# A change to a kernel

A Trainium2 kernel in Tile. Each change is traced through the code before it is run; then its result is given, and at the end why.

## The inputs

From the reference program:

~~~python
D_MODEL = 1024
BATCH = 1
SEQ = 256
DEPTH = 1
N_META = 16
EPS = 1e-6
BLOCK = 128
D_RNN = D_MODEL
RG_BLOCKS = 8
RG_BS = D_RNN // RG_BLOCKS
CONV_W = 4
RG_C = 8.0
MLA_HEADS = 16
Q_LORA = 384
KV_LORA = 256
QK_NOPE = 64
QK_ROPE = 32
V_DIM = 64
ROPE_BASE = 10000.0
PEER_HEADS = 8
PEER_NKEYS = 128
PEER_EXPERTS = PEER_NKEYS * PEER_NKEYS
PEER_QDIM = 256
PEER_TOPK = 16
IN_SIZES = (D_RNN, D_RNN, Q_LORA, KV_LORA, QK_ROPE, D_MODEL, D_MODEL)
IN_SPLITS = tuple(int(s) for s in np.cumsum(IN_SIZES)[:-1])
D_IN = int(sum(IN_SIZES))
DEPTH_2 = 2
N_A_LAYERS = DEPTH_2 // 2
N_B_LAYERS = DEPTH_2 - N_A_LAYERS
HEAD_DIM = 64
SB_HEADS = D_MODEL // HEAD_DIM
SWA_Q_HEADS = D_MODEL // HEAD_DIM
SWA_KV_HEADS = 4
SWA_GROUP = SWA_Q_HEADS // SWA_KV_HEADS
WINDOW = 128
Q_BLOCK = 128
D_FF = 2816
ROPE_THETA = 10000.0
RMS_EPS = 1e-6
FFN_RES_SCALE = 0.5
_drawn_inputs = setup_inputs
def setup_inputs(seed=0):
    out = dict(first_inputs(seed))
    for name, value in second_inputs(seed + 1).items():
        if name != "x":
            out[name + "_2"] = value
    return out
def setup_inputs(seed=0):
    import zlib
    import numpy as np
    out = dict(_drawn_inputs(seed))
    spreads = {}
    factors = {'norm1_g': 3.878,
     'rg_ba': 8.0,
     'rg_bx': 7.241,
     'q_norm_g': 7.607,
     'kv_norm_g': 7.747,
     'final_g': 4.714,
     'ffn1_norm_2': 4.788,
     'mix_norm_2': 3.901,
     'ffn2_norm_2': 5.967,
     'kv_norm_2': 8.0,
     'swa_sinks_2': 53.056,
     'final_norm_2': 8.289}
    for name, (base, spread) in spreads.items():
        noise = np.random.default_rng([zlib.crc32(name.encode()), seed]).standard_normal(out[name].shape)
        drawn = base * np.exp(spread * noise) if base else spread * noise
        out[name] = __import__('jax').numpy.asarray(drawn.astype(out[name].dtype))
    for name, factor in factors.items():
        out[name] = (out[name] * factor).astype(out[name].dtype)
    return out
~~~

## The kernel

This version passes the check below. Parts that the changes do not touch are left out, as marked.

~~~python
from contextlib import ExitStack
import numpy as np
import concourse.bass as bass
import concourse.tile as tile
from concourse import mybir
F32 = mybir.dt.float32
F32R = mybir.dt.float32r
U32 = mybir.dt.uint32
AF = mybir.ActivationFunctionType
OP = mybir.AluOpType
AX = mybir.AxisListType
PSUM = bass.MemoryType.PSUM
D = 1024
KB = 8
NM = 16
S = 256
T = NM + S
EPS = 1e-6
NEG = -1e30
HEADS = 16
# ... lines 21 to 32 stand in the diff
               ("kvn", 2), ("norm2", 8), ("f10", 8), ("mix0", 8), ("f20", 8), ("kvn2", 8), ("f11", 8),
               ("mix1", 8), ("f21", 8), ("tiny", 1)):
    PV[_n] = (_off, _w)
    _off += _w
# ... lines 37 to 43 stand in the diff
C1 = {}
_off = 0
for _n, _w in (("csq", 256), ("mask", T)):
    C1[_n] = (_off, _w)
    _off += _w
NC1 = _off
C2 = {}
_off = 0
for _n, _w in (("tri", 128), ("smask", 128), ("perm", 128), ("cos", 256), ("sin", 256), ("mask", 384)):
# ... lines 53 to 76 stand in the diff
    def g(self, n, k=None):
        o, w = PV[n]
        return self.pv[:, o:o + w] if k is None else self.pv[:, o + k:o + k + 1]
# ... lines 80 to 111 stand in the diff
        self.pump(i)
        self.ci += 1
# ... lines 114 to 120 stand in the diff
    def lin_b(self, ps, w, c0, xT, nk, n0, n1):
        self.lin_bs([(ps, w)], c0, xT, nk, n0, n1)
    def lin_bs(self, pairs, c0, xT, nk, n0, n1, ks=None):
        mm = self.nc.tensor.matmul
        xhi, xlo = xT
        for k in ks or range(nk):
            s = slice(c0 + k * 128, c0 + (k + 1) * 128)
            for ps, (whi, wlo) in pairs:
                mm(ps, whi[:, s], xhi[:, k, n0:n1], start=(k == 0), stop=False)
                mm(ps, whi[:, s], xlo[:, k, n0:n1], start=False, stop=False)
                mm(ps, wlo[:, s], xhi[:, k, n0:n1], start=False, stop=(k == nk - 1))
    def row_a(self, acc, w, xT, k, first, last):
        mm = self.nc.tensor.matmul
        whi, wlo = w
        xhi, xlo = xT
        for tb in range(2):
            t = slice(tb * 128, (tb + 1) * 128)
            for h in range(2):
                mm(acc[tb * 2 + h], xhi[:, k, t], whi[:, h * 512:(h + 1) * 512], start=first, stop=False)
            for h in range(2):
                mm(acc[tb * 2 + h], xhi[:, k, t], wlo[:, h * 512:(h + 1) * 512], start=False, stop=False)
            for h in range(2):
                mm(acc[tb * 2 + h], xlo[:, k, t], whi[:, h * 512:(h + 1) * 512], start=False, stop=last)
    def acc4(self):
        return [self.ps.tile([128, 512], F32, name="acc", tag="acc") for _ in range(4)]
    def bank(self, n=512, p=128):
        t = self.ps.tile([128, 512], F32, name="b", tag="b")
        return t[:p, :n]
    def split(self, hi, lo, src, scale=None):
        nc = self.nc
        if scale is None:
            nc.scalar.activation(hi, src, AF.Copy)
            nc.vector.tensor_sub(out=lo, in0=src, in1=hi.bitcast(F32))
        else:
            nc.scalar.activation(hi, src, AF.Identity, scale=scale)
            nc.vector.scalar_tensor_tensor(lo, src, scale, hi.bitcast(F32), op0=OP.mult, op1=OP.subtract)
    def tail(self, acc, rows):
        mm = self.nc.tensor.matmul
        n = len(rows)
        for i in range(4):
            t = slice((i // 2) * 128, (i // 2) * 128 + 128)
            c = slice((i % 2) * 512, (i % 2) * 512 + 512)
            for j, ((whi, wlo), (xhi, xlo), k) in enumerate(rows):
                mm(acc[i], xhi[:, k, t], whi[:, c], start=False, stop=False)
                mm(acc[i], xhi[:, k, t], wlo[:, c], start=False, stop=False)
                mm(acc[i], xlo[:, k, t], whi[:, c], start=False, stop=j == n - 1)
    def rstd(self, r, a, b, p=128):
        nc = self.nc
        nc.gpsimd.tensor_scalar(r, a, b, EPS, op0=OP.add, op1=OP.add)
        nc.gpsimd.tensor_tensor(out=r, in0=r, in1=self.c("half")[:p, 0:1], op=OP.pow)
    def diag(self, pool, r, tb):
        d = pool.tile([128, 128], F32, name=f"dg{tb}", bufs=1)
        self.nc.vector.tensor_scalar(d, self.ident, r, None, op0=OP.mult)
        return d
    def residual(self, pool, h, acc, scale, final=None, ahead=False):
# ... lines 176 to 181 left out
        dg = []
        for tb in range(2):
            q, t, r1, r12 = (r[:, 2 * i + tb:2 * i + tb + 1] for i in range(4))
            for i in (2 * tb, 2 * tb + 1):
# ... lines 186 to 191 left out
                if final:
                    hg, g = final
                    nc.vector.tensor_mul(out=hg[i], in0=h[:, tb, s], in1=g[i % 2])
                    nc.scalar.activation(acc[i], hg[i], AF.Square, scale=1.0 / 32, accum_out=s2[:, i:i + 1])
                if i == 2:
                    self.losplits(self.li)
                    dg.append(self.diag(pool, r[:, 6:7], 0))
            a, b = slice(2 * tb, 2 * tb + 1), slice(2 * tb + 1, 2 * tb + 2)
            if final:
                nc.gpsimd.tensor_scalar(q, ss[:, a], ss[:, b], EPS, op0=OP.add, op1=OP.add)
                nc.gpsimd.tensor_add(out=t, in0=s2[:, a], in1=s2[:, b])
                nc.gpsimd.tensor_scalar(t, q, EPS, t, op0=OP.mult, op1=OP.add)
                nc.gpsimd.tensor_tensor(out=r12, in0=t, in1=self.c("half")[:, 0:1], op=OP.pow)
            else:
                self.rstd(r12, ss[:, a], ss[:, b])
        dg.append(self.diag(pool, r[:, 7:8], 1))
        if ahead:
            self.pump(self.ci, 1)
            self.losplits(self.ci + 1)
        return dg, r
    def to_T(self, outs, x, dg, by_k=False):
        nc = self.nc
        bk = [self.ps.tile([128, 512], F32, name=n, tag=n) for n in ("b", "b", "acc", "acc", "acc", "acc")]
        p = [bk[k][:, :S] if k < 6 else bk[k - 2][:, S:2 * S] for k in range(KB)]
        order = [(tb, k) for tb in range(2) for k in range(KB)]
        for tb, k in sorted(order, key=lambda o: o[::-1]) if by_k else order:
            xb = x[2 * tb + k // 4][:, (k % 4) * 128:(k % 4 + 1) * 128]
            nc.tensor.matmul(p[k][:, tb * 128:tb * 128 + 128], xb, dg[tb], start=True, stop=True)
        def out(hi, lo, gain):
            for k in range(KB):
                self.split(hi[:, k, :], lo[:, k, :], p[k], gain[:, k:k + 1])
        (hi, lo), gain = outs[0]
        out(hi, lo, gain)
# ... lines 225 to 228 left out
    def bcast(self, dst, src, n):
        self.nc.scalar.dma_start(out=dst, in_=bass.AP(tensor=src.tensor, offset=src.offset, ap=[[0, 128], [1, n]]))
    def plan_block1(self):
        A, p = self.A, self.plan
        for i in range(22):
            p.append(A["w_in"][i])
        for i in range(2):
            p.append(A["w_v"][i])
        for i in range(8):
            p.append(A["w_qk"][i])
            p.append(A["w_in"][22 + 2 * i])
            p.append(A["w_in"][23 + 2 * i])
        for n in ("w_attn_out", "w_rnn_out"):
            for i in range(8):
                p.append(A[n][i])
        for k in range(8):
            p.append(A["w_out"][k * 128:(k + 1) * 128, :])
    def block1(self, h, spool):
        nc, tc, A = self.nc, self.tc, self.A
        mm = nc.tensor.matmul
        with ExitStack() as ctx:
# ... lines 250 to 255 stand in the diff
            def T1(name, shape, dt=F32):
                n = shape[0] * shape[1]
                t = big.tile([128, KB * T], dt, name=name, tag="t8")[:, :n]
                return t.rearrange("p (a b) -> p a b", b=shape[1])
            def W1(n=T):
# ... lines 261 to 263 left out
            nc.sync.dma_start(out=self.cst, in_=A["cst"])
# ... lines 265 to 267 left out
            self.prefetch(-2)
            c1 = one.tile([128, NC1], F32, name="c1")
# ... lines 270 to 274 left out
            self.prefetch(0)
# ... lines 276 to 285 left out
            hs = self.halves(h)
            def sums(i, x, acc, dve):
                c = sq[:x.shape[0], i // 2, (i % 2) * 512:(i % 2) * 512 + 512]
                if dve:
                    nc.vector.scalar_tensor_tensor(c, x, 1.0 / 1024, x, op0=OP.mult, op1=OP.mult, accum_out=acc)
                else:
                    nc.scalar.activation(c, x, AF.Square, scale=1.0 / 32, accum_out=acc)
            for i in range(2):
                sums(i, hm[:, i * 512:i * 512 + 512], ss[:16, 4 + i:5 + i], i)
            self.rstd(rm, ss[:16, 4:5], ss[:16, 5:6], 16)
            nc.vector.tensor_scalar(dm, self.ident[:16, :16], rm, None, op0=OP.mult)
            pm = self.bank(128)
            for k in range(KB):
                mm(pm[:, k * 16:k * 16 + 16], hm[:, k * 128:k * 128 + 128], dm, start=True, stop=True)
            for i in range(4):
                sums(i, hs[i], ss[:, i:i + 1], i % 2)
                if i % 2:
                    self.rstd(r[:, i // 2:i // 2 + 1], ss[:, i - 1:i], ss[:, i:i + 1])
            dg = [self.diag(sm, r[:, tb:tb + 1], tb) for tb in range(2)]
            n1m = W1(128).rearrange("p (a b) -> p a b", b=16)
            nc.vector.tensor_tensor(out=n1m, in0=pm.rearrange("p (a b) -> p a b", b=16),
                                    in1=g1[:, :, None].to_broadcast([128, KB, 16]), op=OP.mult)
# ... lines 308 to 316 left out
            CB = ((ckv, 2, 256, T, self.g("kvn"), ckvT, ((0, 128), (128, 128), (256, 16))),
# ... lines 318 to 334 left out
                nc.gpsimd.tensor_tensor(out=cs, in0=cs, in1=self.c("half")[:, 0:1].to_broadcast([128, 5]), op=OP.pow)
# ... lines 336 to 344 left out
            def cnorm2mm(ds):
                ps = []
# ... lines 347 to 353 left out
            def cnorm3(i, p):
                src, nb, n, width, gain, dst, tbs = CB[i]
# ... lines 356 to 361 left out
            def cnorm4(i, ys):
                hi, lo = CB[i][5]
# ... lines 364 to 396 left out
            for c in range(KB):
# ... lines 398 to 405 left out
                elif c == 3:
                    cp = cnorm2mm(ds)
# ... lines 408 to 431 left out
            for hf in range(2):
                whi, wlo = self.chunk()
# ... lines 434 to 475 left out
            def rnn_scan(c):
                u = W1()
                nc.gpsimd.tensor_mul(out=u, in0=rr[:, c, :], in1=iy[:, c, :])
                hs = W1()
# ... lines 480 to 483 left out
            st = {}
# ... lines 485 to 495 left out
                p = self.ps.tile([128, 512], F32, name="acc", tag="acc")[:, :T]
# ... lines 497 to 505 left out
                p = self.ps.tile([128, 512], F32, name="acc", tag="acc")
# ... lines 507 to 537 left out
            def pv(hh):
# ... lines 539 to 541 left out
                if hh % 2 == 0:
                    st["o"] = self.ps.tile([128, 512], F32, name="acc", tag="acc")
# ... lines 544 to 580 left out
            ya = [self.ps.tile([128, 512], F32, name="acc", tag="acc")[:, :S] for _ in range(2)]
            ya = list(zip(ya, self.chunks(2)))
# ... lines 583 to 591 left out
            for c in range(KB):
                if c < 2:
                    p = ya[c][0]
                else:
                    p = self.bank(S)
                    self.lin_b(p, self.chunk(), 0, oT, KB, 0, S)
# ... lines 598 to 601 left out
                self.split(hrT[0][:, c, :], hrT[1][:, c, :], gel[:, c, :])
                nc.vector.tensor_mul(out=sg[1][:, c, :], in0=p, in1=sg[1][:, c, :])
            mT = (T8("mhi", F32R, S), T8("mlo", F32R, S))
            for c in range(KB):
                p = self.bank(S)
                self.lin_b(p, self.chunk(), 0, hrT, KB, 0, S)
# ... lines 608 to 610 left out
                self.split(mT[0][:, c, :], mT[1][:, c, :], t)
            acc = self.acc4()
            for k in range(KB - 3):
                self.row_a(acc, self.chunk(), mT, k, k == 0, False)
            self.tail(acc, [(w, mT, KB - 3 + i) for i, w in enumerate(self.chunks(3))])
            return self.residual(spool, h, acc, 1.0, ahead=True)[0]
# ... lines 617 to 623 stand in the diff
            p.append(A["peer_wq"][2 * hd + 1])
# ... lines 625 to 631 stand in the diff
            p.append(V[b * 128:(b + 1) * 128, :])
# ... lines 633 to 662 stand in the diff
                if hd == 0:
                    self.lin_bs(list(zip(ps, self.chunks(2))), 0, x2T, KB, 0, S)
# ... lines 665 to 674 stand in the diff
                        c = tb * 256 + j * 128
                        mm(p[:, c:c + 128], qs[j][:, tb * 128:(tb + 1) * 128], keys[:, j, :], start=True, stop=True)
                nc.scalar.activation(s.rearrange("p a b -> p (a b)"), p, AF.Copy)
                units += [unit(hd, s, (0,)), unit(hd, s, (1,))] if hd == 0 else [unit(hd, s, (0, 1))]
            def top16(vals, idx, src, scr):
                nc.vector.max(out=vals[:, 0:8], in_=src)
                nc.vector.max_index(out=idx[:, 0:8], in_max=vals[:, 0:8], in_values=src)
                nc.vector.match_replace(out=scr, in_to_replace=vals[:, 0:8], in_values=src, imm_value=-3e38)
                yield
# ... lines 684 to 756 stand in the diff
                    if cur[0] is None:
                        if not units:
                            return
                        cur[0] = units.pop(0)
                    if next(cur[0], "end") == "end":
                        cur[0] = None
            u, owed = 0, 0.0
            for hd in range(8):
                query(hd, units)
                owed += 2 * PACE
                for _ in range(QB):
                    ublock(u)
                    u += 1
# ... lines 770 to 776 stand in the diff
                topk_step(int(owed))
# ... lines 778 to 813 stand in the diff
            rows = []
            for i, w in enumerate(self.chunks(3)):
# ... lines 816 to 822 stand in the diff
            hs = self.halves(h)
            for tb in range(2):
                q, r1 = r[:, tb:tb + 1], r[:, 4 + tb:5 + tb]
                nc.gpsimd.tensor_tensor(out=r1, in0=q, in1=self.c("half")[:, 0:1], op=OP.pow)
                for i in (2 * tb, 2 * tb + 1):
                    nc.gpsimd.tensor_scalar(hs[i], hg[i], r1, 1.0, op0=OP.mult, op1=OP.mult)
            return xT
    def plan_ffn(self, l, f):
        A, p = self.A, self.plan
        wi, wo = A[f"ffn{f}_in"][l], A[f"ffn{f}_out"][l]
        for j in range(NF):
            p.append(wi[2 * j])
            p.append(wi[2 * j + 1])
            if 2 <= j < NF - 1:
                p.append(wo[(j - 2) * 128:(j - 1) * 128, :])
        for j in range(NF - 3, NF):
            p.append(wo[j * 128:(j + 1) * 128, :])
    def plan_block2(self):
        A, p = self.A, self.plan
        self.b2 = len(p)
        self.plan_ffn(0, 1)
        for k in range(8):
            p.append(A["sb_v"][k])
        for c in range(8):
            p.append(A["sb_qk"][c])
            p.append(A["sb_qk"][8 + c])
        for k in range(8):
            p.append(A["sb_o"][k * 128:(k + 1) * 128, :])
        self.plan_ffn(0, 2)
        for i in range(2):
            p.append(A["kv_k"][i])
        for i in range(2):
            p.append(A["kv_v"][i])
        self.plan_ffn(1, 1)
        for i in range(8):
            p.append(A["swa_q"][i])
        for k in range(8):
            p.append(A["swa_o"][k])
        self.plan_ffn(1, 2)
    def xT(self, pool, tag="x"):
        return tuple(pool.tile([128, KB, S], F32R, name=tag + n) for n in ("hi", "lo"))
    def ffn(self, sm, h, xT):
        nc = self.nc
        acc = None
        hT = {}
        for j in range(NF):
            pg, pu = self.bank(S), self.bank(S)
            if j == 0:
                self.lin_bs(list(zip((pg, pu), self.chunks(2))), 0, xT, KB, 0, S)
            else:
                self.lin_b(pg, self.chunk(), 0, xT, KB, 0, S)
                self.lin_b(pu, self.chunk(), 0, xT, KB, 0, S)
# ... lines 875 to 877 left out
            hi = sm.tile([128, 1, S], F32R, name="fhi", bufs=4)
            lo = sm.tile([128, 1, S], F32R, name="flo", bufs=4)
# ... lines 880 to 888 left out
        acc = self.acc4()
# ... lines 890 to 894 left out
    def stick(self, pool, sm, xT, cc):
        nc = self.nc
        mm = nc.tensor.matmul
        v = pool.tile([128, 2, D], F32, name="sbv")
        oT = self.xT(pool, "o")
        acc = self.acc4()
# ... lines 901 to 908 left out
        NG = 4
        qk, Z, E, LB = {}, {}, {}, {}
        def X(c):
# ... lines 912 to 922 left out
                p = self.ps.tile([128, 512], F32, name="acc", tag="acc")[:, :384]
# ... lines 924 to 999 left out
    def shared_kv(self, sm, xT, cc, kT, v, more):
        nc = self.nc
        mm = nc.tensor.matmul
        ts = []
        ps = [self.bank(S), self.bank(S)]
# ... lines 1005 to 1010 left out
        ps = [self.bank(S), self.bank(S)]
        for i in range(2):
            whi, wlo = self.chunk()
# ... lines 1014 to 1021 left out
        for tb in range(2):
# ... lines 1023 to 1025 left out
    def swa(self, pool, sm, xT, cc, kT, v, sinks):
        nc = self.nc
        mm = nc.tensor.matmul
        oT = self.xT(pool, "o")
        st = {}
        RNG = ((0, 0, 128), (1, 128, 384))
        def X(*cs):
            ps = [self.bank(S) for _ in cs]
            ws = self.chunks(2) if len(cs) == 2 else [self.chunk()]
            self.lin_bs(list(zip(ps, ws)), 0, xT, KB, 0, S)
            for c, p in zip(cs, ps):
                st["t", c] = sm.tile([128, S], F32, name="rt")
# ... lines 1038 to 1051 left out
        def score(i):
            c, half = divmod(i, 2)
# ... lines 1054 to 1073 left out
        def weights(i):
# ... lines 1075 to 1077 left out
            for j, c0, c1 in RNG:
                nc.vector.tensor_scalar(s[:, c0:c1], s[:, c0:c1], mx[:, 4 + j:5 + j], None, op0=OP.mult)
        def transp(i):
            s, mx = st.pop(("s", i))
            p = self.bank(384)
            for j in range(3):
                nc.tensor.transpose(p[:, j * 128:(j + 1) * 128], s[:, j * 128:(j + 1) * 128], self.ident)
            pt = sm.tile([128, 384], F32, name="e", bufs=12)
            nc.scalar.activation(pt, p, AF.Copy)
            st["p", i] = pt
        def pv(c):
            tag = "acc" if c < KB - 3 else "b"
            po = self.ps.tile([128, 512], F32, name=tag, tag=tag)
            for half in range(2):
                grp = 2 * (c // 4) + half
                pt = st.pop(("p", 2 * c + half))
                vc = slice(grp * 64, grp * 64 + 64)
                o = po[half * 64:half * 64 + 64, :S]
                mm(o, v[:, 0, vc], pt[:, 0:256], start=True, stop=False)
                mm(o[:, 128:256], v[:, 1, vc], pt[:, 256:384], start=False, stop=True)
            self.split(oT[0][:, c, :], oT[1][:, c, :], po[:, :S])
        rows = self.out_proj(oT)
        FILL = {KB - 1: (1, 1), KB: (1, 1), KB + 1: (1, 0)}
        for c in range(KB + 3):
# ... lines 1102 to 1106 left out
            if c == 0:
                X(0, 1)
            elif c + 1 < KB:
                X(c + 1)
# ... lines 1111 to 1116 left out
            for _ in range(before):
# ... lines 1118 to 1124 left out
            for _ in range(after):
                next(rows)
            if c < KB:
                R1(c)
        return next(rows)
    def block2(self, h, out, xT):
# ... lines 1131 to 1142 stand in the diff
            nc.gpsimd.dma_start(out=c2, in_=A["c2"])
            cc = {n: c2[:, o:o + w] for n, (o, w) in C2.items()}
            sinks = one.tile([128, HEADS], F32, name="sinks")
            self.bcast(sinks, A["sinks"], HEADS)
            kT = one.tile([128, 2, S], F32, name="swk")
            v = one.tile([128, 2, 256], F32, name="swv")
            def norm(acc, scale, *gains):
                dg, _ = self.residual(sm, h, acc, scale)
                outs = [(self.xT((self.xs, pool)[i], "xo"[i]), self.g(g)) for i, g in enumerate(gains)]
                more = self.to_T(outs, self.halves(h), dg)
# ... lines 1153 to 1164 left out
            self.bcast(gain, A["final_norm"], D)
# ... lines 1166 to 1168 left out
            for i in range(4):
                tb, s = i // 2, slice((i % 2) * 512, (i % 2) * 512 + 512)
                nc.vector.scalar_tensor_tensor(h[:, tb, s], acc[i], 0.5, h[:, tb, s], op0=OP.mult, op1=OP.add)
                nc.scalar.activation(acc[i], h[:, tb, s], AF.Square, scale=1.0 / 32, accum_out=ss[:, i:i + 1])
                nc.vector.tensor_mul(out=hg[:, tb, s], in0=h[:, tb, s], in1=gain[:, s])
# ... lines 1174 to 1177 left out
                nc.scalar.activation(hg[:, tb, :512], hg[:, tb, :512], AF.Copy, scale=r)
                nc.sync.dma_start(out=out[tb * 128:(tb + 1) * 128, :512], in_=hg[:, tb, :512])
                nc.vector.tensor_scalar(hg[:, tb, 512:], hg[:, tb, 512:], r, None, op0=OP.mult)
                nc.scalar.dma_start(out=out[tb * 128:(tb + 1) * 128, 512:], in_=hg[:, tb, 512:])
def build(ctx, tc, A):
    net = Net(ctx, tc, A)
    net.plan_block1()
    net.plan_peer()
    net.plan_block2()
    ctx.enter_context(tc.manual_schedule())
# ... lines 1188 to 1198 stand in the diff
    return np.ascontiguousarray(w.reshape(k // 128, 128, n // 128, 128).transpose(2, 1, 0, 3).reshape(n // 128, 128, k))
def _cols(v):
    return np.asarray(v).reshape(-1, 128).T
def layouts(I):
    f = np.float32
    I = {k: np.asarray(v) for k, v in I.items()}
# ... lines 1205 to 1223 left out
    L["keys1"], L["keys2"] = (np.ascontiguousarray(I[n][0].T) for n in ("peer_keys1", "peer_keys2"))
    L["peer_u"] = np.ascontiguousarray(I["peer_u"][0].reshape(128, 128, 8, 128).transpose(0, 3, 2, 1).reshape(128, 128, 1024))
    L["peer_v"] = I["peer_v"][0]
    for n in (1, 2):
        wi = I[f"ffn{n}_w_in_2"]
        L[f"ffn{n}_in"] = np.stack([_blk(np.stack([w[:, :FF].reshape(D, NF, 128), w[:, FF:].reshape(D, NF, 128)], 2)
# ... lines 1230 to 1238 left out
    order = np.array([(2 * (c // 4) + half) * 4 + c % 4 for c in range(8) for half in range(2)])
    L["swa_q"] = _blk(I["swa_w_q_2"][0].reshape(D, 16, 64)[:, order].reshape(D, D))
    L["swa_o"] = np.ascontiguousarray(I["swa_w_o_2"][0].reshape(16, 64, D)[order].reshape(8, 128, D))
    L["final_g"], L["final_norm"], L["sinks"] = I["final_g"], I["final_norm_2"], I["swa_sinks_2"].reshape(-1)
    pv = dict(norm1=I["norm1_g"], convw=I["conv_w"], convb=I["conv_b"], ba=I["rg_ba"], bx=I["rg_bx"],
              lam=I["rg_lambda"], qn=I["q_norm_g"], kvn=I["kv_norm_g"], norm2=I["norm2_g"],
              f10=I["ffn1_norm_2"][0], mix0=I["mix_norm_2"][0], f20=I["ffn2_norm_2"][0], kvn2=I["kv_norm_2"],
              f11=I["ffn1_norm_2"][1], mix1=I["mix_norm_2"][1], f21=I["ffn2_norm_2"][1])
# ... lines 1247 to 1254 stand in the diff
    cos, sin = np.cos(ang), np.sin(ang)
    cos2, sin2 = np.concatenate([cos, cos]), np.concatenate([-sin, sin])
    zz = np.zeros((64, T), f)
    causal = np.where(i[None, :] <= i[:, None], f(0), f(NEG))
    c1 = dict(csq=np.concatenate([np.ones((64, S), f), cos2[:, NM:], sin2[:, NM:]]),
              mask=np.concatenate([np.zeros((128, 144), f), causal], 1))
    L["krot"] = np.concatenate([np.concatenate([zz, cos2, cos2]), np.concatenate([zz, sin2, sin2])], 1)
    L["c1"] = np.ascontiguousarray(np.concatenate([c1[n] for n in C1], 1))
    inv = np.power(f(10000.0), -np.arange(32, dtype=f) / f(32))
    ang = np.arange(S, dtype=f)[None, :] * inv[:, None]
    cos, sin = np.cos(ang), np.sin(ang)
    perm = np.zeros((128, 128), f)
    perm[i, (i // 64) * 64 + (i % 64 + 32) % 64] = 1
    c2 = dict(tri=(i[:, None] > i[None, :]).astype(f), smask=(i[:, None] < i[None, :]).astype(f), perm=perm,
# ... lines 1269 to 1272 left out
def kernel(**inputs):
    import concourse.bacc as bacc
    from concourse.bass_utils import run_bass_kernel_spmd
    arrays = layouts(inputs)
    nc = bacc.Bacc("TRN2", target_bir_lowering=False, num_devices=1)
    A = {n: nc.dram_tensor(n, a.shape, mybir.dt.from_np(a.dtype), kind="ExternalInput").ap() for n, a in arrays.items()}
    A["G"] = nc.dram_tensor("coef", (128 * 128 * S, 1), F32, kind="Internal").ap()
    A["out"] = nc.dram_tensor("out", (S, D), F32, kind="ExternalOutput").ap()
    with tile.TileContext(nc) as tc:
        with ExitStack() as ctx:
            build(ctx, tc, A)
    r = run_bass_kernel_spmd(nc, [arrays], core_ids=[0])
    return r.results[0]["out"].reshape(1, S, D)
~~~

## The check

Each version is built for the chip and then run in the instruction-level simulator with its race detector on. The run must end, and the outputs must be finite and agree with the reference within bounds. A version can fail by a data race, a semaphore race, a deadlock, NaN or inf, wrong values, a read of memory that it has not written, or a refusal by the build. The simulator fills memory that was never written with NaN and refuses most reads of bytes that still belong to an earlier tile. Tile gives a tile its slot at its first write; tiles of one tag take their slots in the order in which the code first writes them, while other ready work may be reordered; a deadlock over slots is found when the kernel is built.

## Change 1, to the kernel above

~~~diff
--- before.py
+++ after.py
@@ -21,12 +21,13 @@
 FF = 2816
 NF = FF // 128
 EXP_BLOCKS = 128
-RING = 49
-PACE = 1.75
-QB = 7
+NU1 = 66
+NU2 = 28
+PACE = 1.7
+QB = 6
 BURST = 1.4
-NBURST = 16
-GB = 4
+NBURST = 14
+NG = S // 4
 PV = {}
 _off = 0
 for _n, _w in (("norm1", 8), ("convw", 32), ("convb", 8), ("ba", 8), ("bx", 8), ("lam", 8), ("qn", 3),
@@ -37,7 +38,7 @@
 NPV = _off
 CST = {}
 _off = 0
-for _n, _w in (("ident", 128), ("ones", 128), ("iota16", 16), ("tok", 2), ("half", 2)):
+for _n, _w in (("ident", 128), ("ones", 128), ("iota", 128), ("half", 2)):
     CST[_n] = (_off, _w)
     _off += _w
 NCST = _off
@@ -53,24 +54,41 @@
     C2[_n] = (_off, _w)
     _off += _w
 NC2 = _off
+class Slots:
+    def __init__(self):
+        self.all, self.occ, self.clock = [], {}, 0
+    def add(self, ap, until=1 << 30):
+        self.all.append([ap, until, self.clock])
+    def take(self, j):
+        free = [s for s in self.all if j < s[1] and not any(o is s for o in self.occ.values())]
+        if not free:
+            return None
+        s = min(free, key=lambda s: (s[1], s[2]))
+        self.occ[j] = s
+        return s[0]
+    def free(self, j):
+        self.clock += 1
+        self.occ.pop(j)[2] = self.clock
 class Net:
     def __init__(self, ctx, tc, A):
         self.tc, self.nc, self.A = tc, tc.nc, A
         self.base = ctx.enter_context(tc.tile_pool(name="base", bufs=1))
-        self.raws = ctx.enter_context(tc.tile_pool(name="raws", bufs=5))
-        self.his = ctx.enter_context(tc.tile_pool(name="his", bufs=4))
-        self.los = ctx.enter_context(tc.tile_pool(name="los", bufs=4))
         self.ps = ctx.enter_context(tc.tile_pool(name="ps", bufs=4, space=PSUM))
         self.plan, self.di, self.si, self.li, self.ci = [], 0, 0, 0, 0
         self.raw, self.hi, self.lo = {}, {}, {}
-        self.RA, self.SA, self.bufs, self.lim = 5, 3, 4, None
-        self.pools = [(self.his, self.los)]
+        self.rs, self.hs, self.ls = Slots(), Slots(), Slots()
+        self.places(self.base, 2, 4, 4)
+        self.RA, self.SA, self.done = 6, 3, 0
         self.b2 = 1 << 30
-        self.side = []
         self.cst = self.base.tile([128, NCST], F32, name="cst")
         self.pv = self.base.tile([128, NPV], F32, name="pv")
         self.ident = self.c("ident")
         self.ones = self.c("ones")
+    def places(self, pool, nr, nh, nl, until=1 << 30):
+        for n, k, sl in (("raw", nr, self.rs), ("whi", nh, self.hs), ("wlo", nl, self.ls)):
+            for i in range(k):
+                dt = F32 if n == "raw" else F32R
+                sl.add(pool.tile([128, 1024], dt, name=f"{n}{i}", bufs=1), until)
     def c(self, n):
         o, w = CST[n]
         return self.cst[:, o:o + w]
@@ -80,32 +98,45 @@
     def pump(self, i, ahead=None):
         nc = self.nc
         ahead = self.SA if ahead is None else ahead
+        while self.done < min(i, self.ci):
+            self.hs.free(self.done)
+            self.ls.free(self.done)
+            self.done += 1
         self.prefetch(i)
-        lim = len(self.plan) if self.lim is None else self.lim
         self.losplits(max(i, self.si - 1))
-        while self.si < min(i + ahead + 1, lim, self.di):
+        while self.si < min(i + ahead + 1, self.di):
             j = self.si
             self.losplits(j - 1)
-            hp, lp = self.pools[0 if j < self.b2 or (j - self.b2) % 6 < 4 else 1]
-            self.hi[j] = hp.tile([128, 1024], F32R, name="whi")
-            self.lo[j] = lp.tile([128, 1024], F32R, name="wlo")
-            nc.scalar.activation(self.hi[j], self.raw[j], AF.Copy)
+            t = self.hs.take(j)
+            if t is None:
+                assert j > i
+                break
+            self.hi[j] = t
+            nc.scalar.activation(t, self.raw[j], AF.Copy)
             self.si += 1
             if j <= i:
                 self.losplits(j)
+        self.prefetch(i)
     def prefetch(self, i):
         nc = self.nc
         while self.di < min(i + self.RA, len(self.plan)):
             j = self.di
-            self.raw[j] = self.raws.tile([128, 1024], F32, name="raw")
-            nc.sync.dma_start(out=self.raw[j], in_=self.plan[j])
+            t = self.rs.take(j)
+            if t is None:
+                break
+            self.raw[j] = t
+            nc.sync.dma_start(out=t, in_=self.plan[j])
             self.di += 1
-            if self.side and j >= 10:
-                self.side.pop(0)()
     def losplits(self, n):
         while self.li <= n and self.li < self.si:
             j = self.li
-            self.nc.vector.tensor_sub(out=self.lo[j], in0=self.raw.pop(j), in1=self.hi[j].bitcast(F32))
+            t = self.ls.take(j)
+            if t is None:
+                assert j > self.ci
+                break
+            self.lo[j] = t
+            self.nc.vector.tensor_sub(out=t, in0=self.raw.pop(j), in1=self.hi[j].bitcast(F32))
+            self.rs.free(j)
             self.li += 1
     def chunk(self):
         i = self.ci
@@ -114,7 +145,7 @@
         return self.hi.pop(i), self.lo.pop(i)
     def chunks(self, n):
         i = self.ci
-        self.pump(i, self.bufs - 1)
+        self.pump(i, 5)
         self.losplits(i + n - 1)
         self.ci += n
         return [(self.hi.pop(j), self.lo.pop(j)) for j in range(i, i + n)]
@@ -250,6 +281,7 @@
             one = ctx.enter_context(tc.tile_pool(name="b1one", bufs=1))
             big = ctx.enter_context(tc.tile_pool(name="b1big", bufs=10))
             sm = ctx.enter_context(tc.tile_pool(name="b1sm", bufs=2))
+            self.places(one, 3, 0, 0, self.p1)
             def T8(name, dt=F32, n=T):
                 t = big.tile([128, KB, T], dt, name=name, tag="t8")
                 return t if n == T else t[:, :, :n]
@@ -617,7 +649,7 @@
     def plan_peer(self):
         A, p = self.A, self.plan
         V = A["peer_v"]
-        self.vplan = []
+        self.p1 = len(p)
         u = 0
         for hd in range(8):
             p.append(A["peer_wq"][2 * hd])
@@ -625,7 +657,7 @@
             for _ in range(QB):
                 p.append(A["peer_u"][u])
                 u += 1
-        while u < 2 * RING:
+        while u < NU1 + NU2:
             p.append(A["peer_u"][u])
             u += 1
         for b in range(EXP_BLOCKS):
@@ -633,30 +665,48 @@
             if u < EXP_BLOCKS:
                 p.append(A["peer_u"][u])
                 u += 1
-    def zero_g(self, pool):
-        nc = self.nc
-        z = pool.tile([128, 512], F32, name="zeros")
-        nc.gpsimd.memset(z, 0.0)
-        gv = self.A["G"].rearrange("(a p f) o -> a p (f o)", p=128, f=512)
-        for a in range(64):
-            self.side.append(lambda a=a: nc.sync.dma_start(out=gv[a], in_=z))
     def peer(self, h, dg, spool):
         nc, tc, A = self.nc, self.tc, self.A
         mm = nc.tensor.matmul
-        G = A["G"]
         with ExitStack() as ctx:
             one = ctx.enter_context(tc.tile_pool(name="p1", bufs=1))
-            sm = ctx.enter_context(tc.tile_pool(name="psm", bufs=2))
-            acts = ctx.enter_context(tc.tile_pool(name="pact", bufs=RING))
-            tk = ctx.enter_context(tc.tile_pool(name="ptk", bufs=1))
+            wctx = ctx.enter_context(ExitStack())
+            ring = one.tile([128, EXP_BLOCKS, S], F32, name="ring")
+            work = wctx.enter_context(tc.tile_pool(name="p2", bufs=1)).tile([128, 2560], F32, name="work")
+            top = ring[:, 112:, :].rearrange("p a b -> p (a b)")
+            used = [0, 0]
+            def carve(shape, dt=F32, src=0):
+                n = int(np.prod(shape))
+                t = (top, work)[src][:, used[src]:used[src] + n]
+                used[src] += n
+                assert used[src] <= (4096, 2560)[src]
+                t = t if dt == F32 else t.bitcast(dt)
+                names = "abcde"[:len(shape)]
+                return t.rearrange(f"p ({' '.join(names)}) -> p {' '.join(names)}", **dict(zip(names, shape)))
             x2T = self.xT(self.xs)
             self.to_T([(x2T, self.g("norm2"))], self.halves(h), dg)
-            keys = one.tile([128, 2, 128], F32, name="keys")
-            nc.scalar.dma_start(out=keys[:, 0, :], in_=A["keys1"])
-            nc.scalar.dma_start(out=keys[:, 1, :], in_=A["keys2"])
-            spacer = one.tile([1, 1], F32, name="spacer")
-            io16 = self.c("iota16")
-            scat = []
+            hd_ = A["G"][0:128 * 2048, :].rearrange("(p f) o -> p (f o)", f=2048)
+            h_ = h.rearrange("p a b -> p (a b)")
+            nc.gpsimd.dma_start(out=hd_, in_=h_)
+            back = self.b2 - 12
+            self.rs.add(h[:, 0, :], back)
+            for b in (100, 104, 108):
+                self.rs.add(ring[:, b:b + 4, :].rearrange("p a b -> p (a b)"), self.p1 + 16 + NU1)
+            keys = carve((2, 128))
+            nc.gpsimd.dma_start(out=keys[:, 0, :], in_=A["keys1"])
+            nc.gpsimd.dma_start(out=keys[:, 1, :], in_=A["keys2"])
+            iota = self.c("iota")
+            io16 = iota[:, :16]
+            res = carve((3, 2, 128))
+            qt = [carve((S,)) for _ in range(3)]
+            sct = [carve((2, 256)) for _ in range(2)]
+            t12, i12f, pqf = (carve((2, 2, 16)) for _ in range(3))
+            i12, pq = (carve((2, 2, 16), U32) for _ in range(2))
+            scr = carve((256,), F32, 1)
+            cand = carve((16, 16), F32, 1)
+            sel = carve((2, 16), U32, 1)
+            sums = carve((16,), F32, 1)
+            oh = carve((2, 2, 16, 16), F32, 1)
             def query(hd, units):
                 qs = []
                 ps = [self.bank(S), self.bank(S)]
@@ -665,10 +715,10 @@
                 for p in ps:
                     if hd:
                         self.lin_b(p, self.chunk(), 0, x2T, KB, 0, S)
-                    q = sm.tile([128, S], F32, name="q", bufs=3)
-                    nc.scalar.activation(q, p, AF.Copy)
-                    qs.append(q)
-                s = sm.tile([128, 2, 256], F32, name="sc", bufs=2)
+                    qt.append(qt.pop(0))
+                    nc.scalar.activation(qt[-1], p, AF.Copy)
+                    qs.append(qt[-1])
+                s = sct[hd % 2]
                 p = self.bank(512)
                 for tb in range(2):
                     for j in range(2):
@@ -684,73 +734,50 @@
                 nc.vector.max(out=vals[:, 8:16], in_=scr)
                 nc.vector.max_index(out=idx[:, 8:16], in_max=vals[:, 8:16], in_values=scr)
                 yield
+            late = []
             def unit(hd, s, tbs):
-                t12 = tk.tile([128, 2, 2, 16], F32, name="t12")
-                i12 = tk.tile([128, 2, 2, 16], U32, name="i12")
-                i12f = tk.tile([128, 2, 2, 16], F32, name="i12f")
-                scr = tk.tile([128, 256], F32, name="scr")
-                ts = tk.tile([128, 2, 16], F32, name="ts")
-                sel = tk.tile([128, 2, 16], U32, name="sel")
+                hk = slice(hd * 16, hd * 16 + 16)
                 for tb in tbs:
                     for j in range(2):
                         yield from top16(t12[:, tb, j, :], i12[:, tb, j, :], s[:, tb, j * 128:(j + 1) * 128], scr[:, :128])
-                    cand = tk.tile([128, 16, 16], F32, name="cand")
                     nc.vector.tensor_add(out=cand, in0=t12[:, tb, 0, :, None].to_broadcast([128, 16, 16]),
                                          in1=t12[:, tb, 1, None, :].to_broadcast([128, 16, 16]))
                     yield
-                    yield from top16(ts[:, tb, :], sel[:, tb, :], cand.rearrange("p a b -> p (a b)"), scr)
-                gg = sm.tile([128, 2, 16], F32, name="gg", bufs=3)
-                t = slice(tbs[0], tbs[-1] + 1)
-                n = len(tbs)
-                nc.vector.tensor_sub(out=gg[:, t], in0=ts[:, t], in1=ts[:, t, 0:1].to_broadcast([128, n, 16]))
-                nc.scalar.activation(gg[:, t], gg[:, t], AF.Exp)
-                nc.vector.tensor_copy(out=i12f[:, t], in_=i12[:, t])
-                pqf = tk.tile([128, 2, 2, 16], F32, name="pqf")
-                pq = tk.tile([128, 2, 2, 16], U32, name="pq")
-                nc.vector.tensor_scalar(pq[:, t, 0, :], sel[:, t], 4, None, op0=OP.logical_shift_right)
-                nc.vector.tensor_scalar(pq[:, t, 1, :], sel[:, t], 15, None, op0=OP.bitwise_and)
-                nc.vector.tensor_copy(out=pqf[:, t], in_=pq[:, t])
-                yield
-                ex = tk.tile([128, 2, 2, 16], F32, name="ex")
-                for tb in tbs:
+                    yield from top16(res[:, 2, tb, hk], sel[:, tb, :], cand.rearrange("p a b -> p (a b)"), scr)
+                    while late:
+                        late.pop(0)()
+                    nc.vector.tensor_copy(out=i12f[:, tb], in_=i12[:, tb])
+                    nc.vector.tensor_scalar(pq[:, tb, 0, :], sel[:, tb], 4, None, op0=OP.logical_shift_right)
+                    nc.vector.tensor_scalar(pq[:, tb, 1, :], sel[:, tb], 15, None, op0=OP.bitwise_and)
+                    nc.vector.tensor_copy(out=pqf[:, tb], in_=pq[:, tb])
+                    nc.vector.tensor_tensor(out=oh[:, tb].rearrange("p j a b -> p (j a) b"),
+                                            in0=pqf[:, tb].rearrange("p j a -> p (j a)")[:, :, None].to_broadcast([128, 32, 16]),
+                                            in1=io16[:, None, :].to_broadcast([128, 32, 16]), op=OP.is_equal)
                     for j in range(2):
-                        oh = tk.tile([128, 16, 16], F32, name="oh")
-                        nc.vector.tensor_tensor(out=oh, in0=pqf[:, tb, j, :, None].to_broadcast([128, 16, 16]),
-                                                in1=io16[:, None, :].to_broadcast([128, 16, 16]), op=OP.is_equal)
-                        nc.vector.tensor_mul(out=oh, in0=oh, in1=i12f[:, tb, j, None, :].to_broadcast([128, 16, 16]))
-                        nc.vector.tensor_reduce(out=ex[:, tb, j, :], in_=oh, axis=AX.X, op=OP.add)
-                        yield
-                sums = tk.tile([128, 2], F32, name="sums")
-                nc.vector.tensor_reduce(out=sums[:, t], in_=gg[:, t], axis=AX.X, op=OP.add)
-                nc.vector.reciprocal(sums[:, t], sums[:, t])
-                nc.vector.tensor_mul(out=gg[:, t], in0=gg[:, t], in1=sums[:, t, None].to_broadcast([128, n, 16]))
-                ad = sm.tile([128, 2, 16], U32, name="ad", bufs=3)
-                for tb in tbs:
-                    nc.vector.tensor_scalar(ex[:, tb, 1, :], ex[:, tb, 1, :], float(S), self.c("tok")[:, tb:tb + 1],
-                                            op0=OP.mult, op1=OP.add)
-                    nc.vector.scalar_tensor_tensor(ad[:, tb, :], ex[:, tb, 0, :], float(128 * S), ex[:, tb, 1, :],
-                                                   op0=OP.mult, op1=OP.add)
-                for tb in tbs:
-                    for j in range(16):
-                        nc.gpsimd.memset(spacer, 0.0)
-                        x = nc.gpsimd.indirect_dma_start(
-                            out=G, out_offset=bass.IndirectOffsetOnAxis(ap=ad[:, tb, j:j + 1], axis=0),
-                            in_=gg[:, tb, j:j + 1], in_offset=None, compute_op=OP.add)
-                        for (h0, t0, x0) in scat:
-                            if t0 != tb or h0 == hd:
-                                tc.declare_no_dep(x.ins, x0.ins, reason="other cells: another token or expert")
-                        scat.append((hd, tb, x))
-                yield
-            act = {}
+                        nc.gpsimd.tensor_mul(out=oh[:, tb, j], in0=oh[:, tb, j],
+                                             in1=i12f[:, tb, j, None, :].to_broadcast([128, 16, 16]))
+                    late.append(lambda tb=tb: nc.vector.tensor_reduce(out=res[:, 0:2, tb, hk], in_=oh[:, tb], axis=AX.X,
+                                                                      op=OP.add))
+                    yield
+            pair = {}
+            built = [0]
             def ublock(b):
-                if b % 2 == 0:
-                    act["p"] = self.ps.tile([128, 512], F32, name="b", tag="b")
-                p = act["p"]
-                self.lin_b(p[:, (b % 2) * S:(b % 2 + 1) * S], self.chunk(), 0, x2T, KB, 0, S)
-                if b % 2 == 1:
-                    t = acts.tile([128, 512], F32, name="act")
-                    nc.scalar.activation(t, p, AF.Gelu_apprx_tanh)
-                    act[b // 2] = t
+                n = 4 * built[0]
+                if not n:
+                    if b % 2 == 0:
+                        pair["p"] = self.ps.tile([128, 512], F32, name="b", tag="b")
+                    p = pair["p"]
+                    self.lin_b(p[:, (b % 2) * S:(b % 2 + 1) * S], self.chunk(), 0, x2T, KB, 0, S)
+                    if b % 2 == 1:
+                        nc.scalar.activation(ring[:, b - 1:b + 1, :].rearrange("p a b -> p (a b)"), p,
+                                             AF.Gelu_apprx_tanh)
+                    return
+                p = self.bank(S)
+                self.lin_b(p, self.chunk(), 0, x2T, KB, 0, S)
+                nc.scalar.activation(p[:, :n], p[:, :n], AF.Gelu_apprx_tanh)
+                if n < S:
+                    nc.scalar.activation(ring[:, b, n:], p[:, n:], AF.Gelu_apprx_tanh)
+                nc.vector.tensor_mul(out=ring[:, b, :n], in0=p[:, :n], in1=ring[:, b, :n])
             units, cur = [], [None]
             def topk_step(n):
                 for _ in range(n):
@@ -770,7 +797,7 @@
                     owed += PACE * (BURST if u < NBURST else 1)
                     topk_step(int(owed))
                     owed -= int(owed)
-            while u < 2 * RING:
+            while u < NU1:
                 ublock(u)
                 u += 1
                 owed += PACE
@@ -778,36 +805,85 @@
                 owed -= int(owed)
             while units or cur[0] is not None:
                 topk_step(1)
-            Gv = G.rearrange("(n p t) o -> p n (t o)", p=128, t=S)
-            gt = {}
-            def gload(i):
-                if i * GB < EXP_BLOCKS:
-                    gt[i] = sm.tile([128, GB, S], F32, name="gt", bufs=2)
-                    nc.gpsimd.dma_start(out=gt[i], in_=Gv[:, i * GB:(i + 1) * GB, :])
-            gload(0)
-            gload(1)
+            gg = res[:, 2].rearrange("p t (h k) -> p (t h) k", k=16)
+            nc.vector.tensor_sub(out=gg[:, :, 1:], in0=gg[:, :, 1:], in1=gg[:, :, 0:1].to_broadcast([128, 16, 15]))
+            nc.vector.memset(gg[:, :, 0:1], 0.0)
+            nc.scalar.activation(gg, gg, AF.Exp)
+            while late:
+                late.pop(0)()
+            nc.vector.tensor_reduce(out=sums, in_=gg, axis=AX.X, op=OP.add)
+            nc.vector.reciprocal(sums, sums)
+            nc.vector.tensor_mul(out=gg, in0=gg, in1=sums[:, :, None].to_broadcast([128, 16, 16]))
+            ublock(u)
+            ublock(u + 1)
+            u += 2
+            rT = h[:, 1, :768].rearrange("p (a b) -> p a b", b=S)
+            for c0, n in ((0, 2), (2, 1)):
+                p = self.ps.tile([128, 512], F32, name="acc", tag="acc")
+                for i in range(2 * n):
+                    nc.tensor.transpose(p[:, i * 128:(i + 1) * 128], res[:, c0 + i // 2, i % 2, :], self.ident)
+                nc.scalar.activation(rT[:, c0:c0 + n, :].rearrange("p a b -> p (a b)"), p[:, :n * S], AF.Copy)
+            used[1] = 0
+            et = [carve((4, 128), F32, 1) for _ in range(3)]
+            at = [carve((4, 128), F32, 1) for _ in range(2)]
+            st = {}
+            def onehots(g):
+                if g >= NG:
+                    return
+                t0 = 4 * g
+                e, a = et[g % 3], at[g % 2]
+                for i in range(4):
+                    nc.gpsimd.tensor_scalar(e[:, i, :], iota, rT[:, 1, t0 + i:t0 + i + 1], None, op0=OP.is_equal)
+                for i in range(4):
+                    nc.vector.tensor_scalar(a[:, i, :], iota, rT[:, 0, t0 + i:t0 + i + 1], rT[:, 2, t0 + i:t0 + i + 1],
+                                            op0=OP.is_equal, op1=OP.mult)
+                st[g] = (e, a)
+            def group(g, nb):
+                t0 = 4 * g
+                e, a = st.pop(g)
+                p = self.ps.tile([128, 512], F32, name="acc", tag="acc")
+                for i in range(4):
+                    mm(p[:, i * 128:(i + 1) * 128], e[:, i, :], a[:, i, :], start=True, stop=True)
+                pg = p.rearrange("p (t b) -> p b t", b=128)
+                onehots(g + 1)
+                nc.vector.tensor_mul(out=ring[:, :nb, t0:t0 + 4], in0=pg[:, :nb, :], in1=ring[:, :nb, t0:t0 + 4])
+                nc.scalar.activation(ring[:, nb:, t0:t0 + 4], pg[:, nb:, :], AF.Copy)
+                built[0] = g + 1
+            onehots(0)
+            g = 0
+            for i in range(2, NU2):
+                ublock(u)
+                u += 1
+                while g * (NU2 - 2) < NG * (i - 1):
+                    group(g, u)
+                    g += 1
+            self.rs.add(h[:, 1, :], back)
+            wctx.close()
             acc = self.acc4()
             cT = {}
+            cp = ctx.enter_context(tc.tile_pool(name="p3", bufs=2))
             def coef(b2):
-                b = 2 * b2
-                if b % GB == 0:
-                    gload(b // GB + 2)
-                c = act.pop(b2)
-                nc.vector.tensor_mul(out=c, in0=c, in1=gt[b // GB][:, b % GB:b % GB + 2, :].rearrange("p a b -> p (a b)"))
-                hi = sm.tile([128, 2, S], F32R, name="chi", bufs=2)
-                lo = sm.tile([128, 2, S], F32R, name="clo", bufs=2)
-                self.split(hi.rearrange("p a b -> p (a b)"), lo.rearrange("p a b -> p (a b)"), c)
-                cT[b2] = (hi, lo)
+                hi, lo = cT[b2] = cp.tile([128, 2, S], F32R, name="chi"), cp.tile([128, 2, S], F32R, name="clo")
+                self.split(hi.rearrange("p a b -> p (a b)"), lo.rearrange("p a b -> p (a b)"),
+                           ring[:, 2 * b2:2 * b2 + 2, :].rearrange("p a b -> p (a b)"))
+            def room(b, n=4):
+                return ring[:, b:b + n, :].rearrange("p a b -> p (a b)")
             coef(0)
-            gain = []
             for b in range(EXP_BLOCKS - 3):
+                if b == 32:
+                    self.rs.add(room(0), self.b2)
+                    self.rs.add(room(4), self.b2)
                 if b == EXP_BLOCKS // 2:
+                    gain = [room(16, 2), room(18, 2)]
                     for i in range(2):
-                        gain.append(acts.tile([128, 512], F32, name="act"))
-                        self.bcast(gain[i], A["final_g"][i * 512:i * 512 + 512], 512)
+                        src = A["final_g"][i * 512:i * 512 + 512]
+                        nc.gpsimd.dma_start(out=gain[i], in_=bass.AP(tensor=src.tensor, offset=src.offset,
+                                                                     ap=[[0, 128], [1, 512]]))
                 if b % 2 == 0 and b // 2 + 1 < EXP_BLOCKS // 2:
                     coef(b // 2 + 1)
                 self.row_a(acc, self.chunk(), cT[b // 2], b % 2, b == 0, False)
+                if self.ci == back + 1:
+                    nc.gpsimd.dma_start(out=h_, in_=hd_)
                 if u < EXP_BLOCKS:
                     ublock(u)
                     u += 1
@@ -816,7 +892,7 @@
                 b = EXP_BLOCKS - 3 + i
                 rows.append((w, cT[b // 2], b % 2))
             self.tail(acc, rows)
-            hg = [acts.tile([128, 512], F32, name="act") for _ in range(4)]
+            hg = [room(20 + 2 * i, 2) for i in range(4)]
             dg, r = self.residual(spool, h, acc, 1.0, (hg, gain), ahead=True)
             xT = self.xT(self.xs)
             self.to_T([(xT, self.g("f10"))], hg, dg)
@@ -1131,12 +1207,10 @@
         nc, tc, A = self.nc, self.tc, self.A
         with ExitStack() as ctx:
             one = ctx.enter_context(tc.tile_pool(name="q1", bufs=1))
-            his2 = ctx.enter_context(tc.tile_pool(name="his2", bufs=2))
-            los2 = ctx.enter_context(tc.tile_pool(name="los2", bufs=2))
             pool = ctx.enter_context(tc.tile_pool(name="q2", bufs=1))
             sm = ctx.enter_context(tc.tile_pool(name="q3", bufs=2))
-            self.pools.append((his2, los2))
-            self.SA, self.bufs, self.lim = 4, 6, None
+            self.places(one, 3, 2, 2)
+            self.SA = 4
             hg = one.tile([128, 2, D], F32, name="hg")
             gain = one.tile([128, D], F32, name="gain")
             c2 = one.tile([128, NC2], F32, name="c2")
@@ -1188,11 +1262,8 @@
     hh = ctx.enter_context(tc.tile_pool(name="hres", bufs=1))
     h = hh.tile([128, 2, D], F32, name="h")
     sp = ctx.enter_context(tc.tile_pool(name="stats", bufs=2))
-    with tc.tile_pool(name="z", bufs=1) as zp:
-        net.zero_g(zp)
-        dg = net.block1(h, sp)
+    dg = net.block1(h, sp)
     net.xs = ctx.enter_context(tc.tile_pool(name="xs", bufs=1))
-    net.lim = net.b2 + 4
     net.block2(h, A["out"], net.peer(h, dg, sp))
 def _blk(w):
     k, n = w.shape
@@ -1247,8 +1318,8 @@
     pv["tiny"] = np.full((128,), 1e-34, f)
     L["pv"] = np.ascontiguousarray(np.concatenate([_cols(pv[n]) for n in PV], 1))
     i = np.arange(128)
-    cst = dict(ident=np.eye(128, dtype=f), ones=np.ones((128, 128), f), iota16=np.tile(np.arange(16, dtype=f), (128, 1)),
-               tok=np.stack([i, i + 128], 1).astype(f), half=np.full((128, 2), -0.5, f))
+    cst = dict(ident=np.eye(128, dtype=f), ones=np.ones((128, 128), f), iota=np.tile(np.arange(128, dtype=f), (128, 1)),
+               half=np.full((128, 2), -0.5, f))
     L["cst"] = np.ascontiguousarray(np.concatenate([cst[n] for n in CST], 1))
     inv = np.power(f(10000.0), -np.arange(16, dtype=f) * f(2.0 / 32))
     ang = np.arange(T, dtype=f)[None, :] * inv[:, None]
~~~

### Trace

**1. Hunks.**
- Constants: NU1=66, NU2=28, QB=6, NG=64; `iota` (128 wide) replaces `iota16` and `tok`.
- `Slots` and `places`: fixed [128,1024] tiles replace pools raws/his/los; base holds 2 raw, 4 hi, 4 lo.
- `pump`, `prefetch`, `losplits`, `chunks`: take and free places in Python.
- `block1`: 3 raw places until `p1`.
- `plan_peer`: sets `p1`; `zero_g` removed.
- `peer` head: `ring` [128,128,256], `work` [128,2560], `carve`; `h` saved to `G`; h and ring pieces lent as raw places.
- `query`, `unit`: carved buffers, GpSimd multiply, deferred reduce into `res`; scatter removed.
- `ublock`: Gelu into `ring` or in place in PSUM.
- Softmax, transposes to `rT`, `onehots`, `group` (tag acc).
- `coef`, `room`, gain, h restore, `hg`.
- `block2`: 3/2/2 places; `build`, `layouts` follow.

**2. Slots.** `pump` frees hi/lo only for `done < min(i, ci)`, whose matmuls are already traced. A raw place is freed after the `tensor_sub` that reads it. Tile orders the later overwrite of the same tile. With 4 hi places `chunks(3)` holds i..i+3; the take for i+4 returns None and `j > i` holds. Does any chunk lack a raw place? The two base places never expire, and `pump` prefetches before and after. Keys are freed by index, so nothing is overwritten early.

**3. Block1 places.** `j < s[1]` keeps chunks ≥ p1 out of `b1one`. `residual(ahead=True)` pumps i=p1: chunks p1, p1+1 go to the base raws. Nothing outlives the pool.

**4. SBUF in peer, per partition.** Base places 40960; cst 386·4=1544; pv 142·4=568; h 8192; xs two of [8,256] = 16384; ring 131072; work 10240. Sum 208960, plus padding and `stats` (two [128,128] diags, 1024, and small tiles whose lines are left out): about 210200. The Trainium skill, "SBUF — State Buffer", gives about 208 KiB usable. About 2,600 bytes remain. `p3` is 2 tags × 2 bufs × 2048 = 8192, opened after `wctx.close()` returns 10240. The second `xT(self.xs)` reuses tags xhi/xlo after the last `ublock`. Block1: places 52 KiB against 52 KiB before, and the zeros tile is gone. Block2: 68 KiB against 68 KiB. It fits.

**5. Carve.** `top`: keys 256, res 768, qt 768, sct 1024, five of 64 = 3136 ≤ 4096. Layout: res ends in block 115, qt 116–118, sct 119–122, small ones to 124. `work`: 256+256+32+16+1024 = 1584; second use 3·512+2·512 = 2560, equal to the bound.

**6. Plan against consumption.** 8·(2+6)=64 chunks, u=48; u to 94 gives 46 more. Code: u to 66, two more, then 26 trips to 94. Then V[b] and u pairs for b=0..33; V[b] for b≥34 sits at p1+144+b, so b2=p1+272 and back=p1+260. The orders agree.

**7. Lent ring blocks 100–111.** They take j < p1+82; u-block k≥48 is chunk p1+16+k, so the last is u=65, split before `group(0)` writes there. Before grouping, Gelu writes only blocks ≤68. No overlap in time.

**8. h.** The save DMA reads `h_` before `rs.add(h[:,0,:])`, so the raw DMA waits on it. `rT` overwrites h[:,1,:768] after the save; h[:,1] is lent only after the last `group`. Restore: after `row_a` at b=116 the chunk is p1+260, ci = back+1, and b=116 lies in range(125), so it fires once. Chunks < back were split by then and chunks ≥ back cannot take h. `G` rows 0..262143 are written before the restore reads them, and `residual` reads h afterwards.

**9. unit.** Is `late` drained before `oh` or `i12f` is rewritten? `while late` stands before both. For hd=0: unit (0,) appends; unit (1,) pops that reduce over `oh[:,0]`, then writes `oh[:,1]`. In (0,1) units tb=1 pops tb=0's reduce likewise. The last one is popped after the Exp. `hk` is bound per generator. Shapes: out [128,2,16], in [128,2,16,16]. The GpSimd multiply has SBUF operands only.

**10. Do scores get overwritten early?** `sct[hd%2]` is a fixed buffer, so unit(hd) must be traced before `query(hd+2)` writes it. Yields per tb: 2+2+1+2+1 = 8, taking two per `top16` from its printed lines. A unit costs yields plus one step for "end": hd=0 costs 9+9=18, others 17. The last read of `s` falls in step 12 of a unit (step 13 for hd=0).
Owed per head: 3.4 plus six trips of 2.38 (u<14, after increment) or 1.7.
- Head 0: 17.68; head 1 (u=7..12): 35.36.
- Head 2: 3.4+2.38+8.5 = 14.28, total 49.64.
- Later heads 13.6 each: 63.24, 76.84, 90.44, 104.04.
Steps run before query(h): q2 35, q3 49, q4 63, q5 76, q6 90, q7 104. Needed, last `s` read of unit h−2: 13, 18+12=30, 47, 64, 81, 98. Units are never exhausted early: 17≤18, 35≤35, 49≤52. Every margin is positive, the smallest 104 against 98. `qt` rotates three buffers and each pair is read by the keys matmuls in the same call.

**11. Softmax.** Columns 1: subtract column 0, disjoint from the output; column 0 is then zeroed, exp gives 1. `t h` merges since the t stride 128 = 8·16. `sums` is [128,16].

**12. Transposes.** fp32 [128,128] into columns i·128, order (c, tb), so rT[slot, c, tb·128+tok]. 512 and 256 columns fit one bank each.

**13. group.** p[m,n] = Σ_slot e[slot,m]·a[slot,n], m from i2 (`rT[:,1]`), n from i1 times gate. The removed address was i1·128·S + i2·S + tok, read as (n p t): block i1, partition i2. Same mapping. Four single matmuls with start=True share a bank; the Trainium skill, "PSUM — Partial Sum Buffer", says the flag clears bits only, so data survive. The DVE and ACT reads of one tile are serialized by Tile. `onehots(g+1)` writes `at[(g+1)%2]`, last read by group g−1's matmuls. Both pointer scalars are fp32.

**14. Built columns.** i=2: u=69, g·26<64 gives g=0,1,2 with nb=69. i=27: g·26<1664 reaches g=63, nb=94. Blocks <nb hold Gelu in columns t0..t0+3: early blocks fully, later ones through `ring[:, b, n:]` with n ≤ t0. Blocks ≥nb receive coefficients, which `ublock` multiplies over `[:n]`. At b=69, n=12. After the loop n=256 and `n < S` skips. Copies into blocks 112–127 destroy `res`, keys and scores, all dead after step 12's copies; `et`/`at` overwrite `sums` after its last read.

**15. V phase.** `coef(b//2+1)` reads blocks b+2, b+3; `ublock` finishes 94+b at trip b, so 127 is done at b=33. Last call at b=124 is coef(63); the tail reads cT[62] and cT[63], two live buffers. `room(0)`, `room(4)` are lent at b=32, after coef 0–3. Gain uses blocks 16–19 at b=64, `hg` 20–27; all dead, and disjoint. Rooms expire at b2, so block2's first chunks use base raws.

**16. PSUM slots.** Tags b and acc, 4 each. Transposes and groups hold one acc at a time; `acc4` follows the last group. The pair at u=66,67 is even-aligned with `built` zero.

**17. Forecast.** No fault is established. The riskiest new access is the reuse of `sct[hd%2]`, closed by the 104 steps run against 98 needed; next is the h restore, closed by `self.ci == back + 1` at b=116. Remaining risk lies in the thin SBUF margin and in builder acceptance of the new operands. A pass is expected.

Verdict before the run: it passes the check (chance of passing: 66 in 100).

### Result

The version read memory that it had not written, or went out of bounds.

~~~text
RuntimeError: Attempt to read data for sbuf tensor ring_3057 (id: 199) accessed memory that's potentially conflicting with
  - mhi_2642 (line 286, 
~~~

## Trying a fix

The message, cut after `mhi_2642 (line 286,`, says that a read of `ring_3057` met bytes that still belong to block 1's tile `mhi`: that part of `ring` was never written. The lines are in `ublock`. While `built[0]` is 0 it works in pairs, and only the odd `b` writes `ring`. The pairs end with 66 and 67. At `i = 2` the call `ublock(68)` still sees `n = 0`, fills half of a new pair and writes nothing. With `u = 69`, `group(0, 69)` then reads `ring[:, :nb, t0:t0 + 4]`, block 68 included. `ublock(69)` sees `n = 12` and takes the single path, so the pair is never flushed. A repair has to write block 68 before group 0. Choosing the path by `b < NU1 + 2` does so, and keeps the schedule. The single path then needs guards for empty slices.

~~~diff
--- before.py
+++ after.py
@@ -764,5 +764,5 @@
             def ublock(b):
                 n = 4 * built[0]
-                if not n:
+                if b < NU1 + 2:
                     if b % 2 == 0:
                         pair["p"] = self.ps.tile([128, 512], F32, name="b", tag="b")
@@ -775,8 +775,10 @@
                 p = self.bank(S)
                 self.lin_b(p, self.chunk(), 0, x2T, KB, 0, S)
-                nc.scalar.activation(p[:, :n], p[:, :n], AF.Gelu_apprx_tanh)
+                if n:
+                    nc.scalar.activation(p[:, :n], p[:, :n], AF.Gelu_apprx_tanh)
                 if n < S:
                     nc.scalar.activation(ring[:, b, n:], p[:, n:], AF.Gelu_apprx_tanh)
-                nc.vector.tensor_mul(out=ring[:, b, :n], in0=p[:, :n], in1=ring[:, b, :n])
+                if n:
+                    nc.vector.tensor_mul(out=ring[:, b, :n], in0=p[:, :n], in1=ring[:, b, :n])
             units, cur = [], [None]
             def topk_step(n):
~~~

Blocks 0 to 67 form 34 complete pairs, all with `n = 0`. Block 68 now gets its Gelu over all 256 columns before `group(0, 69)` reads it. From block 69 on, `n` is at least 12 and the path is as before. No space is added, and the half-filled bank of tag `b` disappears. What remains is that the groups, the lent places and the restore of `h` may hide a later fault, though a recount of their orders finds none. Chance of passing: 82 in 100.

The patched version passed the check.

The run confirms that block 68 was the unwritten part: the patched version passed the check, though it was not run on a chip. The patch cures the fault, since `ublock(68)` now writes the whole block before `group(0, 69)`. It adds no ordering beyond that and gives up no part of the change. The guards on `n` were not tested apart from the new condition. No other printed place shows the same slip.

## Why change 1 failed

The rule that decides the case comes from the check: most reads of bytes that still belong to an earlier tile are refused, and this read of `ring` is one of them. It applies here because nothing else fills the gap: the lent places cover blocks 100–111 and `top` starts at 112.

Before the change `ublock` had one path only. It ran in pairs for all 128 blocks, and its consumer took a finished pair with `act.pop(b2)`, so no switch could strand an even half.

A chip would be harmed too (not run): block 68 never gets its Gelu, and stale bytes are multiplied by its coefficients.

The trace in hindsight. Step 14 went wrong. It ran trip i=2 from "u=69" onward and stated "Blocks <nb hold Gelu in columns t0..t0+3: early blocks fully, later ones through `ring[:, b, n:]`". It assumed that block 68 belonged to one of those classes without tracing `ublock(68)`.

Step 16 checked only "The pair at u=66,67 is even-aligned". Counting calls with `built` zero gives blocks 0–68, 69 calls, an odd number, so one pair stays open. Step 7's "Gelu writes only blocks ≤68" holds as an upper bound but hides the gap: in the failing version the last block that gets its Gelu before grouping is 67. Step 17's forecast of a pass inherited step 14's error; the patched version bears out its view of the `sct[hd%2]` reuse and the h restore.

Step 10 is one too high: the last read of `s` is the `match_replace` before the first yield of `top16`, step 11 of a unit (step 12 for hd=0), so 97 are needed against 104. Its conclusion stands.

To carry over. Where a routine defers its write to the second call of a pair and leaves pair mode on a counter changed elsewhere, count the calls made in pair mode and check that the number is even, or that the open half is written out before its block is read. Run the call at the switch by hand and confirm that every block the next reader covers has been written.
